# A change to a kernel

A Trainium2 kernel in raw Bass. Each change is traced through the code before it is run; then its result is given, and at the end why.

## The inputs

From the reference program:

~~~python
D_MODEL = 1024
BATCH = 1
SEQ = 1024
DEPTH = 2
DEC_BATCH = 8
DEC_SEQ = 4
PAST_LEN = 2048
PAGE_SIZE = 128
N_A_LAYERS = DEPTH // 2
N_B_LAYERS = DEPTH - N_A_LAYERS
GLA_HEADS = 4
GLA_DK = D_MODEL // (2 * GLA_HEADS)
GLA_DV = D_MODEL // GLA_HEADS
GLA_QK = GLA_HEADS * GLA_DK
GLA_VD = GLA_HEADS * GLA_DV
GLA_GATE_RANK = 16
GLA_GATE_TAU = 16.0
GLA_CHUNK = 64
GLA_SPLITS = (GLA_QK, 2 * GLA_QK, 2 * GLA_QK + GLA_VD, 2 * GLA_QK + 2 * GLA_VD)
GLA_IN = 2 * GLA_QK + 2 * GLA_VD + GLA_GATE_RANK
ATT_HEAD_DIM = 64
ATT_HEADS = D_MODEL // ATT_HEAD_DIM
ATT_KV_HEADS = max(1, ATT_HEADS // 8)
ATT_GROUP = ATT_HEADS // ATT_KV_HEADS
D_ATT = ATT_HEADS * ATT_HEAD_DIM
KV_W = ATT_KV_HEADS * ATT_HEAD_DIM
WINDOW = 128
WIN_BUF = min(WINDOW, PAST_LEN)
N_BUCKETS = 32
MAX_DISTANCE = 128
D_FF = 2816
CONV_W = 3
EPS = 1e-6
kernel_name = 'yoco_gla_swa_sink_convffn_step'
_drawn_inputs = setup_inputs
def setup_inputs(seed: int = 0) -> dict:
    key = jax.random.key(seed)
    keys = list(jax.random.split(key, 32))
    def nrm(shape, scale):
        return scale * jax.random.normal(keys.pop(), shape, jnp.float32)
    def gain(shape):
        return 1.0 + 0.05 * jax.random.normal(keys.pop(), shape, jnp.float32)
    out = {}
    out['x_prompt'] = nrm((BATCH, SEQ, D_MODEL), 1.0)
    out['x_sample'] = nrm((DEC_BATCH, DEC_SEQ, D_MODEL), 1.0)
    out['state_gla'] = nrm((N_A_LAYERS, DEC_BATCH, GLA_HEADS, GLA_DK, GLA_DV), 0.5)
    out['cache_conv'] = nrm((DEPTH, DEC_BATCH, CONV_W - 1, D_FF), 1.0)
    out['cache_k_win'] = nrm((DEC_BATCH, WIN_BUF, ATT_KV_HEADS, ATT_HEAD_DIM), 1.0)
    out['cache_v_win'] = nrm((DEC_BATCH, WIN_BUF, ATT_KV_HEADS, ATT_HEAD_DIM), 1.0)
    out['g_mix_pre'] = gain((DEPTH, D_MODEL))
    out['g_mix_post'] = gain((DEPTH, D_MODEL))
    out['g_ffn_pre'] = gain((DEPTH, D_MODEL))
    out['g_ffn_post'] = gain((DEPTH, D_MODEL))
    out['w_in_a'] = nrm((N_A_LAYERS, D_MODEL, GLA_IN), D_MODEL ** -0.5)
    out['w_gate_up'] = nrm((N_A_LAYERS, GLA_GATE_RANK, GLA_QK), GLA_GATE_RANK ** -0.5)
    out['b_gate'] = nrm((N_A_LAYERS, GLA_QK), 0.1)
    out['g_gla_out'] = gain((N_A_LAYERS, GLA_DV))
    out['w_out_a'] = nrm((N_A_LAYERS, GLA_VD, D_MODEL), GLA_VD ** -0.5)
    out['g_kv'] = gain((D_MODEL,))
    out['w_kv'] = nrm((D_MODEL, 2 * KV_W), D_MODEL ** -0.5)
    out['rel_bias'] = nrm((N_BUCKETS, ATT_HEADS), 0.5)
    out['w_q_b'] = nrm((N_B_LAYERS, D_MODEL, D_ATT), D_MODEL ** -0.5)
    out['sinks'] = nrm((N_B_LAYERS, ATT_HEADS), 0.5)
    out['w_o_b'] = nrm((N_B_LAYERS, D_ATT, D_MODEL), D_ATT ** -0.5)
    out['w_up'] = nrm((DEPTH, D_MODEL, 2 * D_FF), D_MODEL ** -0.5)
    out['conv_w'] = nrm((DEPTH, CONV_W, D_FF), CONV_W ** -0.5)
    out['conv_b'] = nrm((DEPTH, D_FF), 0.02)
    out['w_down'] = nrm((DEPTH, D_FF, D_MODEL), D_FF ** -0.5)
    return out
def setup_inputs(seed=0):
    import zlib
    import numpy as np
    out = dict(_drawn_inputs(seed))
    spreads = {}
    factors = {'sinks': 8.0, 'conv_b': 3.24}
    for name, (base, spread) in spreads.items():
        noise = np.random.default_rng([zlib.crc32(name.encode()), seed]).standard_normal(out[name].shape)
        drawn = base * np.exp(spread * noise) if base else spread * noise
        out[name] = __import__('jax').numpy.asarray(drawn.astype(out[name].dtype))
    for name, factor in factors.items():
        out[name] = (out[name] * factor).astype(out[name].dtype)
    return out
~~~

## The kernel

This version passes the check below. Parts that the changes do not touch are left out, as marked.

~~~python
import math
from contextlib import ExitStack
import numpy as np
import concourse.bass as bass
from concourse import mybir
fp32 = mybir.dt.float32
fp32r = mybir.dt.float32r
bf16 = mybir.dt.bfloat16
ALU = mybir.AluOpType
ACT = mybir.ActivationFunctionType
AX = mybir.AxisListType
P = 128
# ... lines 13 to 52 left out
HB = HP // WIN
# ... lines 54 to 58 left out
def weight_order():
# ... lines 60 to 106 left out
    def att():
        def query(q):
            X, p = divmod(q, 8)
            put(("aq", X, p), W_M1 + HW * (p // 4) + p % 4)
        def downs(k):
            X, d = divmod(k, 4)
# ... lines 113 to 134 left out
def build(nc, wall, xT, gains, ffnpar, wgate, state, kcT, vc, ck, cv, onehot, masks, smask, bmask,
# ... lines 136 to 143 left out
    with ctx:
# ... lines 145 to 158 left out
        AH = [place(f"act_hi{X}", [P, KT, WX[X]], fp32r) for X in range(2)]
# ... lines 160 to 203 left out
        S = place("gstate", [P, H, DV])
# ... lines 205 to 253 left out
        PS = ctx.enter_context(nc.psum_tensor("banks", [P, 8, 512], fp32))
# ... lines 255 to 307 left out
        ACTS = tally([(i, kind, X) for i, kinds in enumerate((("pre",), ("pre",), ("kv", "mix"), ("pre",)))
# ... lines 309 to 311 left out
        PRE_G = {(0, "pre"): G_MIX_PRE, (1, "pre"): G_FFN_PRE, (2, "kv"): G_KV, (2, "mix"): G_MIX_PRE + 8,
# ... lines 313 to 351 left out
        def project(pe, X, b, c, bank, full, ks=range(KT)):
# ... lines 353 to 387 left out
        def act_square(act, i, kind, X, m):
# ... lines 389 to 391 left out
            elif kind == "post":
                act.wait_ge(dn_add, dn_end(LAST[i, X]))
                before = (1, "pre", 0) if (i, X) == (1, 1) else None
                prior = {(1, 0): (0, "pre", 1), (1, 1): (1, "pre", 0), (2, 0): (1, "pre", 1), (2, 1): (2, "mix", 0),
                         (3, 0): (2, "mix", 1), (3, 1): (3, "pre", 0), (4, 0): (3, "pre", 1), (4, 1): None}[i, X]
# ... lines 397 to 400 left out
            elif i:
# ... lines 402 to 461 left out
        def dve_norm(dve, i, kind, X, m):
            a = ACTS[i, kind, X]
            dve.wait_ge(rs_done, NORMS[i, "kv" if kind == "mix" else kind, X])
            if m:
                dve.wait_ge(al_done, 2 * a - 1)
            elif kind == "mix":
                dve.wait_ge(al_done, 2 * a - 2)
            for n in range(KH):
                last = nc.vector.scalar_tensor_tensor(NM[X][:, n], ACC[X][:, m * KH + n], col(PRE_G[i, kind] + m * KH + n),
                                                      RS[X][:], ALU.mult, ALU.mult)
            last.then_inc(nm_done, 1)
        def act_hi(act, i, kind, X, m):
            a = ACTS[i, kind, X]
            if kind == "mix":
                act.wait_ge(kv_full, KVF[X, 1, len(CHUNKS[X]) - 1])
            act.wait_ge(nm_done, 2 * a - 1 + m)
            nc.scalar.activation(AH[X][:, part(m)], NM[X][:], ACT.Copy).then_inc(ah_done, 1)
# ... lines 479 to 486 left out
        def act_step(act, i, X, step, bank):
            if step in (0, 1):
                act_square(act, i, "post", X, step)
            elif step == 2:
                act_rstd(act, i, "post", X, bank)
                act_h_load(act, i, X, 0)
            elif step == 3:
# ... lines 494 to 499 left out
            elif step == 6:
                act_rstd(act, i, kind, X, bank)
            elif step in (7, 8):
                act_hi(act, i, kind, X, step - 7)
        def dve_step(dve, i, X, step, pairs=(0, 1)):
# ... lines 505 to 507 left out
            elif step in (2, 3):
                dve_post(dve, i, X, step - 2, pairs)
            elif step in (4, 5):
                dve_fold(dve, i, kind, X, step - 4)
            elif step in (6, 7):
                dve_norm(dve, i, kind, X, step - 6)
        def pe_step(pe, i, X, step, bank):
            if step == 2:
                pe_sum(pe, i, "post", X, bank)
            elif step == 6:
# ... lines 518 to 531 left out
        def gla_step(table, u, place_):
            X, h = divmod(u, H)
# ... lines 534 to 538 left out
        def pe_gla(pe):
# ... lines 540 to 573 left out
            def turn(u):
                X, h = divmod(u, H)
# ... lines 576 to 582 left out
                def level(s):
# ... lines 584 to 586 left out
                    elif u:
# ... lines 588 to 596 left out
                def by_token():
                    pe.wait_ge(v_ev_, VR[u, 1, len(CHUNKS[X]) - 1])
                    if u in SUMS_AT:
                        pe.wait_ge(ms_done, NORMS[SUMS_AT[u]])
                    for i in range(HB + X):
                        n = CH if i < HB else SAMP
                        for d in range(2):
                            last = nc.tensor.transpose(PS[0:n, i // 2, (i % 2) * DV + d * P:(i % 2) * DV + (d + 1) * P],
                                                       O[:, d, i * CH:i * CH + n], ident[:])
                    last.then_inc(vt_full, 1)
# ... lines 607 to 666 left out
                by_token()
# ... lines 668 to 732 left out
        def dve_gla(dve):
# ... lines 734 to 821 left out
            def turn(u):
                X, h = divmod(u, H)
# ... lines 824 to 930 left out
        def act_gla(act):
# ... lines 932 to 993 left out
            def turn(u):
                X, h = divmod(u, H)
# ... lines 996 to 1073 left out
                elif u == 0:
# ... lines 1075 to 1152 left out
        def dve_ffn(dve, f):
            l, X = divmod(f, 2)
# ... lines 1155 to 1212 left out
            for t in range(FT):
# ... lines 1214 to 1216 left out
                if f == 1 and t in (11, 13):
                    dve_norm(dve, 2, "mix", 0, (t - 11) // 2)
# ... lines 1219 to 1225 left out
                if t % 2 == 0 and t:
                    adds(t // 2 - 1)
                lo(t)
            adds(FG - 1)
        def act_ffn(act, f):
            l, X = divmod(f, 2)
            n = len(CHUNKS[X])
            W, cv = WX[X], (HP, HUW - 2)[X]
            if X == 0:
                act.wait_ge(dn_full, DN[f, 0])
                act.wait_ge(fp_in, 16 * l + 16)
                act.wait_ge(u0_set, l + 1)
            def bias(t):
                T_, U, C = FT * f + t, UB[:, t % 2], CB[:, t % 2]
                for c, (o, w_) in enumerate(CHUNKS[X]):
                    act.wait_ge(u_full, TILE[f, t, c])
                    if c == 0 and T_ >= 2:
                        act.wait_ge(cn, T_ - 1)
                    bank = t % 2 if n == 1 else c
                    end = min(o + w_, HP)
                    last = nc.scalar.activation(U[:, 2 + o:2 + end], PS[:, bank, 0:end - o], ACT.Copy)
                    if o + w_ > HP:
                        last = nc.scalar.activation(U[:, HUP:HUW].rearrange("p (b s) -> p b s", s=2 + LS)[:, :, 2:2 + LS],
                                                    PS[:, bank, end - o:w_].rearrange("p (b s) -> p b s", s=LS), ACT.Copy)
                    last.then_inc(u_ev, 1)
                round_after(act, ("u", f, t))
                act.wait_ge(u_ev, TILE[f, t, n - 1])
                if X:
                    act.wait_ge(pre, FT * l + t + 1)
                if t >= 2:
                    act.wait_ge(h_made, TILE[f, t - 2, n - 1])
                elif X:
                    act.wait_ge(h_made, TILE[f - 1, FT - 2 + t, 0])
                nc.scalar.activation(C[:, 0:cv], U[:, 2:2 + cv], ACT.Identity, bias=PAR[:, t, 19:20],
                                     scale=PAR[:, t, 18:19]).then_inc(cb, 1)
            def gelu(t):
                C = CB[:, t % 2]
                act.wait_ge(cv2, FT * f + t + 1)
                nc.scalar.activation(C[:, 0:cv], C[:, 0:cv], ACT.Gelu_apprx_tanh).then_inc(gl, 1)
            def hi(t):
                act.wait_ge(h_made, TILE[f, t, n - 1])
                nc.scalar.activation(HH[:, t % 2, 0:W], HF[:, t % 2, 0:W], ACT.Copy).then_inc(hh, 1)
            def downs_done(g):
                act.wait_ge(dn_full, dn_end((f, g)))
                for t in range(2):
                    round_after(act, ("d", f, g, t))
            for t in range(FT):
                bias(t)
                if f == 1 and t == 11:
                    for x, dst in ((0, KTT), (1, VTT)):
                        act.wait_ge(kv_full, KVF[0, x, 0])
                        nc.scalar.activation(dst[:, 0:HP], PS[:, 6 + x, 0:HP], ACT.Copy).then_inc(kv_ev, 1)
                        round_after(act, ("kv", 0, x))
                act.wait_ge(val_full, TILE[f, t, n - 1])
                round_after(act, ("val", f, t))
                if f == 1 and t == 13:
                    act.wait_ge(kt_full, 1)
                    nc.scalar.activation(VTOK[:, 0:HB].rearrange("p a n -> p (a n)"), PS[:, 6], ACT.Copy).then_inc(kt_ev, 1)
                gelu(t)
                if t % 2 == 0 and t:
                    downs_done(t // 2 - 1)
                hi(t)
                step = ACT_STEPS.get(t)
                if step is not None and (step < 4 or f < 3):
                    act_step(act, *FFN_PASS[f], step, 6)
                if f == 1 and t in (11, 13):
                    act_hi(act, 2, "mix", 0, (t - 11) // 2)
                if f == 3 and t == 5:
                    act_y_store(act, 0)
            downs_done(FG - 1)
        def act_y_store(act, X):
            for m in range(2):
                act.wait_ge(ha_done, 2 * POSTS[4, X] - 1 + m)
                for c, a, b, o in SEGS[X]:
                    act.dma_start(yT[c, :, part(m), a:b], ACC[X][:, part(m), o:o + b - a]).then_inc(y_out, 16)
        NIT, PAIRS, WINDOWS = 16 * HB, 16, 8
        def it_of(g):
            q, i = divmod(g, HB)
            X = q // 8
            return X, q, i, HB * X + i, (WIN if g % (8 * HB) % HB == 0 and X == 0 else 0)
# ... lines 1306 to 1316 stand in the diff
            def query(q, ks):
                X, p = divmod(q, 8)
                pe.wait_ge(w_lo, BLK["aq", X, p] + 1)
                for c in range(len(CHUNKS[X])):
                    if ks is not SECOND and q:
                        k = (q - 1) // 2
                        if c == 0 or q != 8:
                            pe.wait_ge(q_ev, AQ[0, 7, 0] if q == 8 else AQ[X, p, c] - len(CHUNKS[X]))
                        if q == 7:
                            pe.wait_ge(kt_ev, 3)
                        if q == 8 and c:
                            pe.wait_ge(dn_add, dn_end(group(1)))
                        if q >= 9 and q % 2 and c:
                            pe.wait_ge(dn_add, dn_end(group(k - 2)))
                        if q >= 11 and q % 2 and c == 0:
                            pe.wait_ge(xsa, 3 * (k - 5) + 3)
                            if q >= 13:
                                pe.wait_ge(ms_done, NORMS[3, "post" if q == 13 else "pre", 0])
                    project(pe, X, BLK["aq", X, p], c, 5 + c, q_full, ks)
            def scores(g):
                X, q, i, blk, x0 = it_of(g)
                if i == 0:
                    pe.wait_ge(q_ev, AQ[X, q % 8, len(CHUNKS[X]) - 1])
                    if g in (0, NIT // 2):
                        pe.wait_ge(kg_in[X], 16 * 2 * NKV)
                if g:
                    pe.wait_ge(sa, g)
                for e in range(2):
                    x = slice(64 * e, 64 * e + 64)
                    last = nc.tensor.matmul(PS[:, e, x0:2 * WIN], Q1[x, q % 2, i * WIN:(i + 1) * WIN],
                                            KG[x, q % 8 // 4, (blk - 1) * WIN + x0:(blk + 1) * WIN], start=True, stop=True)
                last.then_inc(sf, 1)
            def transposed(g):
                X, q, i, blk, x0 = it_of(g)
                pe.wait_ge(sc, g + 1)
                if g >= 2:
                    pe.wait_ge(te, g - 1)
                for e in range(2):
                    for k in range(x0 // WIN, 2):
                        m = 2 * e + k
                        last = nc.tensor.transpose(PS[:, 2 + g % 2, m * P:(m + 1) * P], EX[:, g % 2, e, k * WIN:(k + 1) * WIN],
                                                   ident[:])
                last.then_inc(tf, 1)
            def values(g):
                X, q, i, blk, x0 = it_of(g)
                pe.wait_ge(te, g + 1)
                if g >= 2 and g % 2 == 0:
                    pe.wait_ge(xl, g // 2)
                    if X and g % 8 == 2:
                        pe.wait_ge(xsa, 3 * (g // 8 - 4) + 1)
                o, n = WIN * (g % 2), HD * (q % 8 // 4)
                for e in range(2):
                    for k in range(x0 // WIN, 2):
                        last = nc.tensor.matmul(PS[64 * e:64 * e + 64, 4, o:o + WIN], VTOK[:, blk - 1 + k, n:n + HD],
                                                PT[:, g % 2, 2 * e + k], start=(k == x0 // WIN), stop=(k == 1))
                last.then_inc(of, 1)
            def downs(k, units):
                _, X, d = group(k)
                for t in range(2):
                    pe.wait_ge(w_lo, BLK["ao", X, d, t] + 1)
                if units[0] == 0:
                    pe.wait_ge(xl, 4 * k + 4)
                    if X:
                        pe.wait_ge(xol, d + 1)
                    if k == 0:
                        pe.wait_ge(ms_done, NORMS[2, "kv", 1])
                    elif k == 1:
                        pe.wait_ge(kv_ev, KVF[1, 1, 1])
                    else:
                        pe.wait_ge(q_ev, AQ[1, min(2 * k - 4, 7), 1])
                for m in units:
                    down_unit(pe, X, group(k), m, [BLK["ao", X, d, t] for t in range(2)],
                              [OH1[:, (2 * k + t) % 3] for t in range(2)], [OL1[:, (2 * k + t) % 3] for t in range(2)],
                              6 + m % 2, 2)
            def keys_values(x, m):
                pe.wait_ge(al_done, 2 * ACTS[2, "kv", 1] - 1 + m)
                pe.wait_ge(w_lo, BLK["kv", 1, x] + 1)
                pe.wait_ge(dn_add, dn_end(group(0)))
                for c in range(2):
                    if x:
                        pe.wait_ge(kv_ev, KVF[1, 0, c])
                    project(pe, 1, BLK["kv", 1, x], c, 6 + c, kv_full, (FIRST, SECOND)[m])
            def by_token(r):
                pe.wait_ge(kv_ev, KVF[1, 1, 1])
                pe.wait_ge(q_ev, AQ[0, 6, 0])
                pe.wait_ge(kt_ev, 1 + r)
                tiles = [(VTT, i) for i in range(HB)] if r == 0 else [(VTT, HB), (KTT, HB - 1), (KTT, HB)]
                for x, (src, i) in enumerate(tiles):
                    n = P if i < HB else SAMP
                    last = nc.tensor.transpose(PS[0:n, 5, x * P:(x + 1) * P], src[:, i * P:i * P + n], ident[:])
                last.then_inc(kt_full, 1)
            def s_query(d, e):
                return QS[64 * e:64 * e + 64, 2 * d % 4:2 * d % 4 + 2].rearrange("p t m -> p (t m)")
            def s_scores(d, half):
                if half:
                    pe.wait_ge(xsa, 3 * d + 2)
                else:
                    pe.wait_ge(kc_in, 32 * (d // 2) + 32)
                    pe.wait_ge(q_ev, AQ[1, min(2 * d + 2, 7), 1])
                for e in range(2):
                    x = slice(64 * e, 64 * e + 64)
                    last = nc.tensor.matmul(PS[x, 5, :], s_query(d, e),
                                            KCG[x, 4 * half:4 * half + 4].rearrange("p b k -> p (b k)"), start=True, stop=True)
                last.then_inc(xsf, 1)
            def s_new(d):
                pe.wait_ge(qs_ev, 2 * d + 2)
                for e in range(2):
                    x = slice(64 * e, 64 * e + 64)
                    last = nc.tensor.matmul(PS[x, 4, 2 * WIN:2 * WIN + SAMP], s_query(d, e), KG[x, d // 2, SEQ:T],
                                            start=True, stop=True)
                last.then_inc(xsn, 1)
            def s_transposed(d, r):
                pe.wait_ge(xsc, d + 1)
                if r:
                    pe.wait_ge(xte, 3 * d + r)
                elif d:
                    pe.wait_ge(dn_add, dn_end(group(d + 3)))
                else:
                    pe.wait_ge(dn_add, dn_end(group(3)))
                for b in range(4 * r, 4 * r + 4) if r < 2 else ():
                    last = nc.tensor.transpose(PS[:, 7, b % 4 * P:(b % 4 + 1) * P], SX[:, b * WIN:(b + 1) * WIN], ident[:])
                if r == 2:
                    last = nc.tensor.transpose(PS[0:SAMP, 7, 0:P], SX[:, SEQ:T], ident[:])
                last.then_inc(xtf, 1)
            def s_values(d):
                pe.wait_ge(xte, 3 * d + 3)
                pe.wait_ge(vc_in, 16 * (d // 2) + 16)
                for e in range(2):
                    y = slice(64 * e, 64 * e + 64)
                    for b in range(NB):
                        nc.tensor.matmul(PS[y, 7, 0:2 * SAMP], VCG[:, b], PX[:, b, y], start=(b == 0), stop=False)
                    last = nc.tensor.matmul(PS[y, 7, 0:2 * SAMP], VTOK[0:SAMP, 8, HD * (d // 2):HD * (d // 2) + HD], PXN[:, y],
                                            start=False, stop=True)
                last.then_inc(xof, 1)
            pe.wait_ge(al_done, 2 * ACTS[2, "mix", 0])
# ... lines 1452 to 1459 stand in the diff
                if w < 2 and k < 8:
                    query(2 * k + 1, (FIRST, SECOND)[w])
                elif w < 4 and k < 7:
                    if k == 3 and w == 2:
                        pe.wait_ge(al_done, 2 * ACTS[2, "mix", 1])
                    query(2 * k + 2, (FIRST, SECOND)[w - 2])
                if k == 2 and w < 4:
                    keys_values(w // 2, w % 2)
                if 2 <= s < NIT + 2:
                    transposed(s - 2)
# ... lines 1470 to 1481 stand in the diff
                    if w < 3 and d:
                        s_transposed(d - 1, w)
# ... lines 1484 to 1490 stand in the diff
        def dve_att(dve):
            rest_after(dve, ("aq", 0, 0))
            dve.wait_ge(a_c_in, 16 * 3)
            def biased(g):
                X, q, i, blk, x0 = it_of(g)
                u, r = g % 2, g % 8
                if i < 2:
                    if g >= 2:
                        dve.wait_ge(es, g - 1)
                    p = q % 8
                    nc.vector.tensor_copy(SS[:, u, :, 2 * WIN:NBW], SINK[:, 2 * p:2 * p + 2].unsqueeze(2)).then_inc(sk, 1)
                if i == 0:
                    dve.wait_ge(bi_in[q % 2], 32 * (q // 2) + 32)
                dve.wait_ge(sf, g + 1)
                if g >= 2:
                    dve.wait_ge(es, g - 1)
                nc.vector.tensor_tensor(SS[:, u, :, x0:2 * WIN], PS[:, 0:2, x0:2 * WIN],
                                        BI[:, q % 2, :, x0:],
                                        ALU.add).then_inc(sa, 1)
                dve.wait_ge(sa, g + 1)
                dve.wait_ge(sk, 2 * q + min(i, 1) + 1)
                nc.vector.tensor_reduce(ST[:, r, 0:2], SS[:, u, :, x0:], AX.X, ALU.max).then_inc(mx, 1)
                dve.wait_ge(mx, g + 1)
                nc.vector.tensor_scalar(ST[:, r, 2:4], ST[:, r, 0:2], -1.0, None, ALU.mult).then_inc(mm_, 1)
            def divided(g):
                dve.wait_ge(es, g + 1)
                nc.vector.reciprocal(ST[:, g % 8, 6:8], ST[:, g % 8, 4:6]).then_inc(rc, 1)
            def lo(g):
                X, q, i, blk, x0 = it_of(g)
                x = slice((i - 1) * WIN, (i + 1) * WIN)
                dve.wait_ge(xh, g // 2 + 1)
                nc.vector.tensor_tensor(OL1[:, q % 3, x], PS[:, 4, 0:2 * WIN], OH1[:, q % 3, x].bitcast(fp32),
                                        ALU.subtract).then_inc(xl, 1)
            def adds(k, units):
                X = k // 4
                if k % 4 == 0 and units[0] == 0:
                    dve.wait_ge(h_out[X], 32)
                for m in units:
                    down_add(dve, X, group(k), m, 6 + m % 2, k % 4 == 0)
            def s_new(d):
                dve.wait_ge(xsn, d + 1)
                dve.wait_ge(sb_in[d % 2], 64 * (d // 2) + 64)
                if d:
                    dve.wait_ge(xtf, 3 * d)
                nc.vector.tensor_tensor(SX[:, SEQ:T].rearrange("p (b k) -> p b k", b=NB),
                                        PS[:, 4, 2 * WIN:2 * WIN + SAMP].rearrange("p (b k) -> p b k", b=NB),
                                        SBC[:, d % 2, WIN:WIN + LS].unsqueeze(1).broadcast_to([P, NB, LS]), ALU.add).then_inc(xsa, 1)
            def s_add(d, half):
                dve.wait_ge(xsf, 2 * d + half + 1)
                nc.vector.tensor_tensor(SX[:, 512 * half:512 * half + 512].rearrange("p (b k) -> p b k", b=4),
                                        PS[:, 5].rearrange("p (b k) -> p b k", b=4),
                                        SBC[:, d % 2, 0:WIN].unsqueeze(1).broadcast_to([P, 4, WIN]), ALU.add).then_inc(xsa, 1)
            def s_masked(d):
                dve.wait_ge(xsa, 3 * d + 3)
                nc.vector.tensor_tensor(SX[:, 0:SEQ].rearrange("p (b k) -> p b k", b=NB),
                                        SX[:, 0:SEQ].rearrange("p (b k) -> p b k", b=NB), bc(BM4[:], WIN), ALU.add)
                nc.vector.tensor_tensor(SX[:, SEQ:T], SX[:, SEQ:T], SM4[:], ALU.add).then_inc(xsb, 1)
            def s_max(d):
                dve.wait_ge(xsb, d + 1)
                nc.vector.tensor_reduce(SST[:, 0:1], SX[:], AX.X, ALU.max).then_inc(xmx, 1)
                dve.wait_ge(xmx, 3 * d + 1)
                nc.vector.tensor_tensor(SST[:, 0:1], SST[:, 0:1], SKS[:, d:d + 1], ALU.max).then_inc(xmx, 1)
                dve.wait_ge(xmx, 3 * d + 2)
                nc.vector.tensor_tensor(SST[:, 2:3], SKS[:, d:d + 1], SST[:, 0:1], ALU.subtract)
                nc.vector.tensor_scalar(SST[:, 1:2], SST[:, 0:1], -1.0, None, ALU.mult).then_inc(xmx, 1)
            def s_scaled(d):
                dve.wait_ge(xex, d + 1)
                nc.vector.tensor_tensor(SST[:, 4:5], SST[:, 4:5], SST[:, 5:6], ALU.add).then_inc(xrc, 1)
                dve.wait_ge(xrc, 2 * d + 1)
                nc.vector.reciprocal(SST[:, 6:7], SST[:, 4:5]).then_inc(xrc, 1)
                dve.wait_ge(xrc, 2 * d + 2)
                nc.vector.tensor_scalar(SX[:], SX[:], SST[:, 6:7], None, ALU.mult).then_inc(xsc, 1)
            def s_lo(d):
                dve.wait_ge(xoh, d + 1)
                for t in range(2):
                    slot = (2 * (d + 4) + t) % 3
# ... lines 1567 to 1574 stand in the diff
                if 1 <= s <= NIT:
                    divided(s - 1)
                if s < NIT:
                    biased(s)
                if w == 2 and k < 8:
                    rest_after(dve, ("aq", (2 * k + 1) // 8, (2 * k + 1) % 8))
                    if k == 2:
                        rest_after(dve, ("kv", 1, 0))
                elif w == 4 and k < 7:
                    rest_after(dve, ("aq", (2 * k + 2) // 8, (2 * k + 2) % 8))
                    if k == 2:
                        rest_after(dve, ("kv", 1, 1))
                elif w == 0 and k >= 2:
                    for t in range(2):
                        rest_after(dve, ("ao", (k - 2) // 4, (k - 2) % 4, t))
                if w >= 4 and 1 <= k < 8:
                    units = len(down_units((k - 1) // 4)) // 4
                    adds(k - 1, range((w - 4) * units, (w - 3) * units))
# ... lines 1593 to 1602 stand in the diff
                        s_masked(d)
                    elif w == 7:
# ... lines 1605 to 1612 stand in the diff
        def act_att(act):
            act.wait_ge(cn_out, 16)
            def query(q):
                X, p = divmod(q, 8)
                if q >= 2:
                    act.wait_ge(sf, HB * (q - 1))
                for c, (o, w_) in enumerate(CHUNKS[X]):
                    act.wait_ge(q_full, AQ[X, p, c])
                    if X and c:
                        if p >= 4:
                            act.wait_ge(xsf, 2 * ((p - 4) // 2) + 2)
                        nc.scalar.activation(QS[:, p % 4], PS[:, 5 + c, w_ - SAMP:w_], ACT.Copy, scale=HD ** -0.5).then_inc(qs_ev, 1)
                    nc.scalar.activation(Q1[:, q % 2, o:o + w_], PS[:, 5 + c, 0:w_], ACT.Copy, scale=HD ** -0.5).then_inc(q_ev, 1)
                round_after(act, ("aq", X, p))
            def exps(g):
                X, q, i, blk, x0 = it_of(g)
                u, r = g % 2, g % 8
                act.wait_ge(mm_, g + 1)
                if g >= 2:
                    act.wait_ge(tf, g - 1)
                for e in range(2):
                    last = nc.scalar.activation(EX[:, u, e, x0:], SS[:, u, e, x0:], ACT.Exp, bias=ST[:, r, 2 + e:3 + e],
                                                accum_out=ST[:, r, 4 + e:5 + e])
                last.then_inc(es, 1)
            def scaled(g):
                X, q, i, blk, x0 = it_of(g)
                act.wait_ge(rc, g + 1)
                for e in range(2):
                    x = EX[:, g % 2, e, x0:2 * WIN]
                    last = nc.scalar.activation(x, x, ACT.Copy, scale=ST[:, g % 8, 6 + e:7 + e])
                last.then_inc(sc, 1)
            def turned(g):
                X, q, i, blk, x0 = it_of(g)
                u = g % 2
                act.wait_ge(tf, g + 1)
                if g >= 2:
                    act.wait_ge(of, g - 1)
                if x0:
                    nc.scalar.activation(PT[:, u, 1:4:2], PS[:, 2 + u].rearrange("p (m q) -> p m q", q=P)[:, 1:4:2],
                                         ACT.Copy).then_inc(te, 1)
                else:
                    nc.scalar.activation(PT[:, u].rearrange("p m q -> p (m q)"), PS[:, 2 + u], ACT.Copy).then_inc(te, 1)
            def hi(g):
                X, q, i, blk, x0 = it_of(g)
                x = slice((i - 1) * WIN, (i + 1) * WIN)
                act.wait_ge(of, g + 1)
                if q >= 3:
                    act.wait_ge(dn_full, dn_end(group((q - 3) // 2)))
                nc.scalar.activation(OH1[:, q % 3, x], PS[:, 4, 0:2 * WIN], ACT.Copy).then_inc(xh, 1)
            def keys_values(x):
                for c, (o, w_) in enumerate(CHUNKS[1]):
                    act.wait_ge(kv_full, KVF[1, x, c])
                    if x == 0 and c == 0:
                        act.wait_ge(kg_in[0], 16 * 2 * NKV)
                        act.wait_ge(kt_full, 1)
                    nc.scalar.activation((KTT, VTT)[x][:, o:o + w_], PS[:, 6 + c, 0:w_], ACT.Copy).then_inc(kv_ev, 1)
                round_after(act, ("kv", 1, x))
            def by_token(r):
                act.wait_ge(kt_full, 2 + r)
                if r == 0:
                    nc.scalar.activation(VTOK[:, HB:2 * HB].rearrange("p a n -> p (a n)"), PS[:, 5], ACT.Copy).then_inc(kt_ev, 1)
                else:
                    nc.scalar.activation(VTOK[0:SAMP, 8], PS[0:SAMP, 5, 0:P], ACT.Copy)
                    nc.scalar.activation(KTOK[:, 0], PS[:, 5, P:2 * P], ACT.Copy)
                    nc.scalar.activation(KTOK[0:SAMP, 1], PS[0:SAMP, 5, 2 * P:3 * P], ACT.Copy).then_inc(kt_ev, 1)
            def s_exps(d):
                act.wait_ge(xmx, 3 * d + 3)
                nc.scalar.activation(SX[:], SX[:], ACT.Exp, bias=SST[:, 1:2], accum_out=SST[:, 4:5])
                nc.scalar.activation(SST[:, 5:6], SST[:, 2:3], ACT.Exp).then_inc(xex, 1)
            def s_turned(d, r):
                act.wait_ge(xtf, 3 * d + r + 1)
                if d and r == 0:
                    act.wait_ge(xof, d)
                if r < 2:
                    nc.scalar.activation(PX[:, 4 * r:4 * r + 4].rearrange("p b n -> p (b n)"), PS[:, 7], ACT.Copy).then_inc(xte, 1)
                else:
                    nc.scalar.activation(PXN[:], PS[0:SAMP, 7, 0:P], ACT.Copy).then_inc(xte, 1)
            def s_hi(d):
                act.wait_ge(xof, d + 1)
                act.wait_ge(dn_full, dn_end(group(d + 3)))
                for t in range(2):
                    last = nc.scalar.activation(OH1[:, (2 * (d + 4) + t) % 3, HP:WM], PS[:, 7, SAMP * t:SAMP * t + SAMP], ACT.Copy)
                last.then_inc(xoh, 1)
            def downs_done(k):
                act.wait_ge(dn_full, dn_end(group(k)))
# ... lines 1698 to 1705 stand in the diff
                if 1 <= s <= NIT:
                    scaled(s - 1)
                if s < NIT:
                    exps(s)
                if 2 <= s < NIT + 2:
                    turned(s - 2)
                if w == 1 and k < 8:
# ... lines 1713 to 1724 stand in the diff
                    elif w < 3 and d:
                        s_turned(d - 1, w)
                    elif w == 3 and d:
# ... lines 1728 to 1735 stand in the diff
                sp.wait_ge(sa, HB * (q - 1))
            for e in range(2):
                sp.dma_start(BI[:, q % 2, e], bass.AP(r_dram.tensor, (2 * (q % 8) + e) * (P * RL) + (WIN - 1),
                                                      [[RL - 1, P], [1, 2 * WIN]])).then_inc(bi_in[q % 2], 16)
        def sp_sample_bias(sp, d):
            if d >= 2:
                sp.wait_ge(xsa, 3 * (d - 2) + 3)
            for t in range(2):
                for e in range(2):
                    y = 64 * e + 32 * t
                    sp.dma_start(SBC[y:y + 32, d % 2], bass.AP(r_dram.tensor, (4 * d + 2 * t + e) * (P * RL) + (WIN - 1),
                                                               [[0, NB], [RL - 1, LS], [1, WIN + LS]])).then_inc(sb_in[d % 2], 16)
        def sp_keys(sp, X):
            sp.wait_ge(kv_ev, KVF[X, 0, len(CHUNKS[X]) - 1])
            for n in range(NKV):
                for e in range(2):
                    sp.dma_start(KG[64 * e:64 * e + 64, n, HALF[X][0]:HALF[X][0] + WX[X]],
                                 KTT[64 * n:64 * n + 64, 0:WX[X]]).then_inc(kg_in[X], 16)
        def sp_windows(sp):
            sp.wait_ge(kt_ev, 3)
            sp.dma_start(vwin_p, VTOK[:, 7]).then_inc(kw_out, 16)
            sp.dma_start(kwin_p, KTOK[:, 0]).then_inc(kw_out, 16)
            for dst, tile, old in ((vwin_s, VTOK[0:SAMP, 8], cv), (kwin_s, KTOK[0:SAMP, 1], ck)):
                for b in range(NB):
                    sp.dma_start(dst[b, WIN - LS:WIN], tile[b * LS:(b + 1) * LS]).then_inc(kw_out, 16)
                sp.dma_start(dst[:, 0:WIN - LS], old[:, LS:WIN]).then_inc(kw_out, 16)
        def sp_key_cache(sp, n):
            if n:
                sp.wait_ge(xsf, 4 * n)
            for e in range(2):
                sp.dma_start(KCG[64 * e:64 * e + 64], kcT[64 * n:64 * n + 64]).then_inc(kc_in, 16)
        def sp_value_cache(sp, n):
            if n:
                sp.wait_ge(xof, 2 * n)
            sp.dma_start(VCG[:], vc[:, :, 64 * n:64 * n + 64]).then_inc(vc_in, 16)
        def sp_rest(sp):
            for b in range(BLK["u", 0, 0], NW):
                w_load(sp, b)
                name = names[b]
                if name in (("u", 0, 1), ("u", 2, 1)):
                    l = name[1] // 2
                    sp.wait_ge(dn_full, DN[2 * l, 0])
                    if l:
                        sp.wait_ge(cn_out, 16)
                    sp.dma_start(PAR[:], ffnpar[l]).then_inc(fp_in, 16)
                elif name == ("u", 1, 14):
                    sp_keys(sp, 0)
                elif name == ("aq", 0, 2):
                    sp.wait_ge(cn, FT * 2)
                    sp.dma_start(conv_new[0], CN[:]).then_inc(cn_out, 16)
                    sp.wait_ge(dn_full, dn_end((1, FG - 1)))
                    sp.wait_ge(rb_out, 16)
                    sp_bias(sp, 0)
                    sp_bias(sp, 1)
                    for dst, src in ((BM4, bmask4), (SM4, smask4), (SKS, sinks[1, :, 0:2 * NKV])):
                        sp.dma_start(dst[:], src).then_inc(a_c_in, 16)
                elif name == ("aq", 0, 5):
                    sp_bias(sp, 2)
                    sp_bias(sp, 3)
                elif name == ("ao", 0, 1, 0):
                    sp_bias(sp, 5)
                    sp_keys(sp, 1)
                elif name in BIAS_AFTER:
                    sp_bias(sp, BIAS_AFTER[name])
                if name == ("aq", 1, 1):
                    sp_windows(sp)
                elif name == ("aq", 1, 2):
                    sp.wait_ge(kg_in[1], 16 * 2 * NKV)
                    sp.wait_ge(kw_out, 16 * 20)
                    sp_key_cache(sp, 0)
                    sp_value_cache(sp, 0)
                    sp_sample_bias(sp, 0)
                    sp_sample_bias(sp, 1)
                elif name == ("aq", 1, 5):
                    sp_sample_bias(sp, 2)
                elif name == ("ao", 1, 1, 1):
                    sp_key_cache(sp, 1)
                    sp_sample_bias(sp, 3)
                elif name == ("ao", 1, 2, 1):
                    sp_value_cache(sp, 1)
# ... lines 1816 to 1859 left out
        def _(dve):
# ... lines 1861 to 1868 left out
            for m in range(2):
                dve_norm(dve, 0, "pre", 0, m)
# ... lines 1871 to 1882 left out
        def _(act):
# ... lines 1884 to 1889 left out
            act_hi(act, 0, "pre", 0, 0)
            w_round(act, 2)
            act_hi(act, 0, "pre", 0, 1)
# ... lines 1893 to 2020 left out
~~~

## The check

Each version is built for the chip and then run in the instruction-level simulator with its race detector on. The run must end, and the outputs must be finite and agree with the reference within bounds. A version can fail by a data race, a semaphore race, a deadlock, NaN or inf, wrong values, a read of memory that it has not written, or a refusal by the build. The simulator fills memory that was never written with NaN and refuses most reads of bytes that still belong to an earlier tile. The race detector takes semaphore waits and drains, with what follows from them, as order. Queue order serves between TensorE's matmuls and transposes, except in the row-tile case below; on another engine it does not order a compute instruction's write after an earlier compute instruction's read, whatever the distance. It also counts as data races, when nothing orders them, two engines on one PSUM bank and 32-partition quadrant, reads included; two matmuls from different row tiles of one tiling mode into one bank and quadrant; and two Pool instructions in which different Q7 cores both read or both write the same 16 partitions, the cores being counted from each operand's start partition. A wait on an engine's compute instruction covers its earlier compute instructions. Most reads of SBUF or PSUM bytes last written under another tensor's name are refused, padding included.

## Change 1, to the kernel above

~~~diff
--- before.py
+++ after.py
@@ -1306,11 +1306,11 @@
         def group(k):
             return ("att", k // 4, k % 4)
         ACT_AT = {0: 0, 1: 1, 3: 2, 5: 3, 7: 4, 9: 5, 11: 6, 13: 7, 15: 8,
-                  40: 0, 42: 1, 47: 2, 49: 3, 51: 4, 53: 5, 55: 6, 57: 7, 59: 8}
+                  41: 0, 43: 1, 48: 2, 50: 3, 52: 4, 54: 5, 56: 6, 58: 7, 60: 8}
         DVE_AT = {1: (0,), 2: (1,), 4: (2, (0,)), 5: (2, (1,)), 6: (3,), 8: (4,), 10: (5,), 12: (6,), 14: (7,),
-                  41: (0,), 43: (1,), 48: (2, (0,)), 49: (2, (1,)), 50: (3, (0,)), 51: (3, (1,)), 52: (4,), 54: (5,), 56: (6,), 58: (7,)}
-        PE_AT = {3: 2, 11: 6, 47: 2, 55: 6}
-        SUM_BANK = {3: 6, 11: 6, 47: 5, 55: 5}
+                  42: (0,), 44: (1,), 49: (2, (0,)), 50: (2, (1,)), 51: (3, (0,)), 52: (3, (1,)), 53: (4,), 55: (5,), 57: (6,), 59: (7,)}
+        PE_AT = {3: 2, 11: 6, 48: 2, 56: 6}
+        SUM_BANK = {3: 6, 11: 6, 48: 5, 56: 5}
         def pass_at(s):
             return (2, 1) if s < NIT // 2 else (3, 0)
         def pe_att(pe):
@@ -1452,8 +1452,8 @@
             pe.wait_ge(dn_add, dn_end((1, FG - 1)))
             query(0, ALL)
             pe.wait_ge(kt_ev, 1)
-            for s in range(NIT + 4):
-                k, w = divmod(s, 8)
+            for s in range(NIT + 5):
+                k, w = divmod(s - 1, 8)
                 d = k - 4
                 if s < NIT:
                     scores(s)
@@ -1470,12 +1470,12 @@
                 if w >= 4 and 1 <= k < 8:
                     units = len(down_units((k - 1) // 4)) // 4
                     downs(k - 1, range((w - 4) * units, (w - 3) * units))
-                if d >= 0 and w == 4 and d < 4:
+                if d >= 0 and w == 3 and d < 4:
                     s_new(d)
                 if 3 <= s < NIT + 3:
                     values(s - 3)
-                if s in (20, 22):
-                    by_token((s - 20) // 2)
+                if s in (21, 23):
+                    by_token((s - 21) // 2)
                 if d >= 0:
                     if w in (4, 5) and d < 4:
                         s_scores(d, w - 4)
@@ -1484,7 +1484,7 @@
                     if w == 3 and d:
                         s_values(d - 1)
                 if s in PE_AT:
-                    if s >= 47:
+                    if s >= 48:
                         pe.wait_ge(xsa, 3 * d + 3)
                     pe_step(pe, *pass_at(s), PE_AT[s], SUM_BANK[s])
             downs(7, range(len(down_units(1))))
@@ -1567,8 +1567,8 @@
                     last = nc.vector.tensor_tensor(OL1[:, slot, HP:WM], PS[:, 7, SAMP * t:SAMP * t + SAMP],
                                                    OH1[:, slot, HP:WM].bitcast(fp32), ALU.subtract)
                 last.then_inc(xol, 1)
-            for s in range(NIT + 4):
-                k, w = divmod(s, 8)
+            for s in range(NIT + 5):
+                k, w = divmod(s - 1, 8)
                 d = k - 4
                 if s >= 4 and s % 2 == 1:
                     lo(s - 4)
@@ -1593,10 +1593,12 @@
                 if d >= 0:
                     if w == 0 and d:
                         s_scaled(d - 1)
-                    elif w == 3 and d:
-                        s_lo(d - 1)
+                    elif w == 3:
+                        if d:
+                            s_lo(d - 1)
+                        if d < 4:
+                            s_new(d)
                     elif w == 5:
-                        s_new(d)
                         s_add(d, 0)
                     elif w == 6:
                         s_add(d, 1)
@@ -1605,8 +1607,8 @@
                         s_max(d)
                 if s in DVE_AT:
                     dve_step(dve, *pass_at(s), *DVE_AT[s])
-                if s in (18, 21):
-                    dve_norm(dve, 2, "mix", 1, (s - 18) // 3)
+                if s in (19, 22):
+                    dve_norm(dve, 2, "mix", 1, (s - 19) // 3)
             adds(7, range(len(down_units(1))))
             for t in range(2):
                 rest_after(dve, ("ao", 1, 3, t))
@@ -1698,8 +1700,8 @@
                 for t in range(2):
                     round_after(act, ("ao", k // 4, k % 4, t))
             query(0)
-            for s in range(NIT + 4):
-                k, w = divmod(s, 8)
+            for s in range(NIT + 5):
+                k, w = divmod(s - 1, 8)
                 d = k - 4
                 if s >= 4 and s % 2 == 1:
                     hi(s - 4)
@@ -1713,12 +1715,12 @@
                     query(2 * k + 1)
                 elif w == 3 and k < 7:
                     query(2 * k + 2)
-                elif w == 7 and k:
+                elif w == 7 and k > 0:
                     downs_done(k - 1)
                 if k == 2 and w in (1, 3):
                     keys_values(w // 2)
-                if s in (20, 22):
-                    by_token((s - 20) // 2)
+                if s in (21, 23):
+                    by_token((s - 21) // 2)
                 if d >= 0:
                     if w == 7:
                         s_exps(d)
@@ -1728,8 +1730,8 @@
                         s_hi(d - 1)
                 if s in ACT_AT:
                     act_step(act, *pass_at(s), ACT_AT[s], SUM_BANK.get(s))
-                if s in (20, 22):
-                    act_hi(act, 2, "mix", 1, (s - 20) // 2)
+                if s in (21, 23):
+                    act_hi(act, 2, "mix", 1, (s - 21) // 2)
             downs_done(7)
         def sp_bias(sp, q):
             if q >= 2:
~~~

### Trace

1. The diff in order.
   - Tables: the second-half keys of `ACT_AT`, `DVE_AT`, `PE_AT` and `SUM_BANK` move by +1; the first half stays.
   - PE loop: `NIT + 5` trips, and `divmod(s - 1, 8)`. `s_new` (bank 4, columns 256:288) goes from `w == 4` to `w == 3`, `by_token` (bank 5) from s = 20, 22 to 21, 23, and the threshold 47 becomes 48.
   - DVE loop: the same bounds. `s_new` (reads bank 4, writes `SX`, increments `xsa`) goes from `w == 5` to `w == 3`, after `s_lo(d - 1)`, with a new `d < 4`. The mix norms go to s = 19, 22.
   - ACT loop: the same bounds, `downs_done` is guarded by `k > 0`, and `by_token` and `act_hi` go to 21, 23.

2. First trip. The passing code has four blocks per query (`scores` at i == 0 needs a new query, `x` spans HP = 512, `WIN` = 128), so HB = 4 and NIT = 64. At s = 0, `divmod(-1, 8)` gives k = -1, w = 7. Could a negative k fire a branch? The PE branches need w < 4, or w >= 4 with `1 <= k`; the DVE ones likewise need `1 <= k` or another w. ACT's w == 7 branch would take k = -1 as true, and `k > 0` closes that. d = -5 skips the sample work.

3. Last trip. s = 68 gives (8, 3), as s = 67 did before. d = 4 runs `s_scaled(3)` at s = 65, `s_transposed(3, 0..2)` at 65..67, and `s_values(3)`, `s_hi(3)`, `s_lo(3)` at 68. `s_new(4)` is blocked by `d < 4` on both engines. The last `hi` and `lo` are g = 63 at s = 67; s = 68 is even. The counts hold.

4. Do queries still arrive in time? `query(2k+1)` is finished by PE and ACT at s = 8k+2, and `scores(8k+4)` needs it at 8k+4. `query(2k+2)` is finished at 8k+4 and needed at 8k+8. ACT's `act.wait_ge(sf, HB * (q - 1))` asks 8k+4 at s = 8k+4, which `scores(8k+3)` supplied. No cycle here.

5. Downs. `downs(0)` starts at PE s = 13 and waits `xl >= 4`, given by `lo(7)` at s = 11. It ends at s = 16. `hi(13)` at ACT s = 17 waits for group(0), already issued at 16. `downs(4)` at s = 45 waits `xol >= 1`, from `s_lo(0)` at s = 44. These close.

6. Banks 5 and 6. `keys_values` runs at s = 17..20 after DVE's `adds(0)` at 13..16. `by_token` at 21 waits for `kv_ev` from ACT s = 20, and `query(7)` at s = 25 still has `pe.wait_ge(kt_ev, 3)`. The post sum at s = 48 has d = 1 and waits `xsa >= 6`, given by `s_add(1, 1)` at DVE s = 47; `query(13)` at s = 49 waits for its `ms_done`. The same holds for 56 and `query(15)` at 57. `act_hi` mix at 21 follows `kv_full` of PE s = 20. All are ordered.

7. `xsa` values: DVE still issues `s_new`, `s_add(0)`, `s_add(1)` per d, so 3d+1, 3d+2 and 3d+3 keep their meanings. The `QS` operands: PE `s_new(d)` waits `qs_ev >= 2d+2`, given by `query(2k+1)` at ACT s = 8k+2. Its overwrite at p + 4 waits for the later `xsf`, which covers `s_new`.

8. Bank 4 is next. PE's `s_new` is at s = 8k+4 in both versions, and in that same trip `values(s - 3)` = `values(8k+1)` follows it. What separates DVE's read from that matmul? The only relevant wait in `values` is under `g >= 2 and g % 2 == 0`, with `if X and g % 8 == 2: pe.wait_ge(xsa, ...)`. It guards `values(8k+2)`; g = 8k+1 is odd and waits only for `te`.
   Before the change, DVE read at s = 8k+5, after `lo(8k+1)`, which waits `xh`, and `hi(8k+1)` waits `of >= 8k+2`. So `values(8k+1)` and ACT's read were both complete.

9. After the change, take k = 4, d = 0, s = 36.
   - PE: `scores(36)`, then the query, `transposed(34)`, `s_new(0)` into bank 4 incrementing `xsn`, then `values(33)` into `PS[.., 4, 128:256]` on all partitions after `te >= 34`.
   - DVE: no `lo` on even s, `divided(35)` waits `es >= 36`, `biased(36)` waits `sf >= 37`, then `s_new(0)` waits `xsn >= 1` and `sb_in[0] >= 64` and reads `PS[:, 4, 256:288]`.
   - `sf = 37` and `xsn = 1` both come from instructions before `values(33)`. The last `lo` was `lo(31)` at s = 35, which proves only `values(31)`. d is 0, so no `s_lo` stands in front. `te >= 34` comes from ACT's `turned(33)`, which follows nothing of DVE's `s_new`. Neither side waits for the other.
   The Trainium skill's PSUM page says any two of TensorE, ScalarE and VectorE on one bank and quadrant at once collide, even at disjoint columns.

10. Does `s_lo` save d >= 1? `s_lo(d - 1)` waits `xoh >= d`, `s_hi(d - 1)` waits `xof >= d`, and `s_values(d - 1)` is issued after `values(8k+1)`. So the PE side is ordered for d = 1..3, and exposed for d = 0.

11. ACT side. `hi(8k+1)` opens ACT's trip 8k+5 and reads `PS[:, 4, 0:256]` after `of >= 8k+2`. Was DVE's `s_new` proved done? Of ACT's printed waits on DVE, the one that reaches furthest is `mm_ >= 8k+5` from `biased(8k+4)`, issued before `s_new`. `rc >= 8k+5` would cover it, but `scaled` comes after `hi` in that trip. Nor does DVE wait for `hi(8k+1)` before `s_new`; it does so in `lo(8k+1)`, one trip later. By the printed lines, the two reads of bank 4 are therefore unordered for every d = 0..3. The check counts reads too.

12. `s_new` writing `SX[:, SEQ:T]` earlier: for d >= 1 it waits `xtf >= 3d`, after the last transpose of d - 1. `sb_in` depends on SP, whose printed waits (among them `kg_in[1]`, `kw_out`, and `xsa` from d - 2) are met before this trip; the weight-load pacing is left out. No cycle appears in printed lines.

13. Weighing: bounds, counts and moved tables close. The forecast is a PSUM bank 4 race first at s = 36: DVE's `s_new(0)` against PE's `values(33)`, and against ACT's `hi(33)`. The missing order does not depend on timing, and values would likely stay right in simulation, so the race detector reports first.

Verdict before the run: it fails with a data race (chance of passing: 4 in 100).

### Result

The version failed with a data race.

~~~text
PsumBankConflict: PSUM bank conflict (core 0): DVE READ(banks) and the earlier PE WRITE(banks) both use PSUM bank 4, partitions 0-31, and nothing orders them: the earlier instruction is PE instruction #8649 and engine DVE is only synchronized with PE instructions through #8647.
Prior Instruction I-20469 :  PE Matmult out=[dt.float32@banks_set+2176:[[4096, 64], [1, 128]]] in=[dt.float32@probs_t_105_set+640:[[1024, 128], [1, 128]], dt.float32@v_tok_109_set+640:[[1152, 128], [1, 64]]] start_tensor_calc=False stop_tensor_calc=True tile_size=(128, 64) tile_position=(0, 0) 
Current Instruction I-4519 : DVE TensorTensor wait:S[s_bias_in0]>=64 out=[dt.float32@s_scores_119_set+1024:[[1056, 128], [1, 32]]] in=[dt.float32@banks_set+2304:[[4096, 128], [1, 32]], dt.float32@s_bias_113_set+128:[[264, 128], [0, 8], [1, 4]]] op=AluOpType.add  update:S[samp_biased]++1
~~~

## Trying a fix

Steps 9 and 11 found it. The message's DVE read is `s_new(0)` at s = 36; PE #8649 is `values(33)` writing bank 4, while DVE holds PE only through #8647, likely the `s_new` matmuls. A repair must place `lo(8k+1)` before DVE's `s_new`, covering `values(8k+1)` and `hi(8k+1)` for all d.

~~~diff
--- before.py
+++ after.py
@@ -1594,9 +1594,8 @@
                     if w == 0 and d:
                         s_scaled(d - 1)
-                    elif w == 3:
-                        if d:
-                            s_lo(d - 1)
-                        if d < 4:
-                            s_new(d)
+                    elif w == 3 and d:
+                        s_lo(d - 1)
+                    elif w == 4:
+                        s_new(d)
                     elif w == 5:
                         s_add(d, 0)
~~~

DVE's `s_new(d)` now stands at s = 8k+5, behind `lo(8k+1)`, whose `xh` wait covers `hi(8k+1)` and `values(8k+1)`. `values(8k+2)` still waits `xsa >= 3d+1`. The loop ends at k = 8, w = 3, so four `s_new` remain and `xsa` keeps its counts. New risk: `adds` and `rest_after` now precede `s_new` in that trip; PE's `downs` precede `values`, but the weight pacing is left out. Another fault of the shift could be hidden, yet passing is likelier. Chance of passing: 85 in 100.

The patched version passed the check.

The run confirms that DVE's later `s_new` removes the conflict with no new fault reported; the patched version was not run on a chip. It cures the fault and gives up only DVE's move one trip earlier. "A repair must place" is too strong: an `xsa` wait in `values(8k+1)`, with `s_new` ahead of `s_lo`, would also order both pairs. At k = 7 no `rest_after` precedes `s_new`, since that branch needs `k < 7`.

## Why change 1 failed

In the original kernel DVE's read at trip 8k+5 stood after `lo(8k+1)`. That waits `xh`, and `hi(8k+1)` waits `of`, so both PE's write and ACT's read were finished. The deciding rule, in the Trainium skill's PSUM page: two engines on one bank and quadrant need an order, even at disjoint columns. That page reports errors and wrong reads, so a chip would be exposed whenever the accesses overlap.

The trace in hindsight. The forecast was right. Step 9 decided it, naming the bank, the trip and the pair that the message reports. Step 10 correctly spares the PE pair for d = 1 to 3, through `s_lo`, `xoh` and `xof`.

Step 11's second race, ACT's `hi(8k+1)` against DVE's `s_new`, is not in the message. The printed lines support it, but "for every d = 0..3" rests partly on left-out lines: at s = 52 (d = 2) ACT also runs step 4 of `act_step`, whose waits are not printed. The patched version does not have this race, since `lo(8k+1)` waits for that `hi`. Step 12's remark on `sb_in` also rested on left-out load pacing. The patched version keeps the shifted tables and the `NIT + 5` bounds, and its pass supports them.

To carry over. When an access to a shared PSUM bank is moved, list every other engine's access to that bank in the same 32-partition quadrants, disjoint columns included, and check that waits on one side or the other still order each pair. Here the wait that ordered them, `xh` in `lo`, stood ahead of the old place and is no longer ahead of the new one.
